# A change to a kernel

A Trainium2 kernel in raw Bass. Each change is traced through the code before it is run; then its result is given, and at the end why.

## The inputs

From the reference program:

~~~python
D_MODEL = 1024
BATCH = 1
SEQ = 1024
DEPTH = 1
CHUNK = 64
RET_HEADS = 8
RET_DQK = 64
RET_DV = 128
SB_HEADS = 8
SB_DH = 64
SB_BLOCK = 128
D_FF = 4 * D_MODEL
ROPE_BASE = 10000.0
EPS = 1e-6
RET_QK = RET_HEADS * RET_DQK
RET_V = RET_HEADS * RET_DV
SB_W = SB_HEADS * SB_DH
IN_SPLITS = (RET_QK, RET_QK, RET_V, RET_V, SB_W, SB_W, SB_W, D_MODEL, D_MODEL)
D_IN = 2 * RET_QK + 2 * RET_V + 3 * SB_W + 2 * D_MODEL
kernel_name = "hybrid_retention_stickbreaking_block"
_drawn_inputs = setup_inputs
def setup_inputs(seed: int = 0) -> dict:
    key = jax.random.key(seed)
    ks = jax.random.split(key, 18)
    nrm = jax.random.normal
    f32 = jnp.float32
    x = nrm(ks[0], (BATCH, SEQ, D_MODEL), f32)
    c = nrm(ks[1], (BATCH, D_MODEL), f32)
    offset = jax.random.randint(ks[2], (BATCH, 1), 0, 256, dtype=jnp.int32) * CHUNK
    positions = (offset + jnp.arange(SEQ, dtype=jnp.int32)[None, :]).astype(jnp.int32)
    ada_w = nrm(ks[3], (DEPTH, D_MODEL, 6 * D_MODEL), f32) * D_MODEL ** -0.5
    ada_b = 0.01 * nrm(ks[4], (DEPTH, 6 * D_MODEL), f32)
    pre_mix_g = 1.0 + 0.02 * nrm(ks[5], (DEPTH, D_MODEL), f32)
    post_mix_g = 1.0 + 0.02 * nrm(ks[6], (DEPTH, D_MODEL), f32)
    pre_ffn_g = 1.0 + 0.02 * nrm(ks[7], (DEPTH, D_MODEL), f32)
    post_ffn_g = 1.0 + 0.02 * nrm(ks[8], (DEPTH, D_MODEL), f32)
    w_in = nrm(ks[9], (DEPTH, D_MODEL, D_IN), f32) * D_MODEL ** -0.5
    ret_gn_g = 1.0 + 0.02 * nrm(ks[10], (DEPTH, RET_V), f32)
    w_ret_branch = nrm(ks[11], (DEPTH, RET_V, D_MODEL), f32) * RET_V ** -0.5
    w_sb_branch = nrm(ks[12], (DEPTH, SB_W, D_MODEL), f32) * SB_W ** -0.5
    w_out = nrm(ks[13], (DEPTH, D_MODEL, D_MODEL), f32) * D_MODEL ** -0.5
    w_ff1 = nrm(ks[14], (DEPTH, D_MODEL, D_FF), f32) * D_MODEL ** -0.5
    w_ff2 = nrm(ks[15], (DEPTH, D_FF, D_MODEL), f32) * D_FF ** -0.5
    return {"x": x, "c": c, "positions": positions, "ada_w": ada_w, "ada_b": ada_b,
            "pre_mix_g": pre_mix_g, "post_mix_g": post_mix_g, "pre_ffn_g": pre_ffn_g,
            "post_ffn_g": post_ffn_g, "w_in": w_in, "ret_gn_g": ret_gn_g,
            "w_ret_branch": w_ret_branch, "w_sb_branch": w_sb_branch, "w_out": w_out,
            "w_ff1": w_ff1, "w_ff2": w_ff2}
def setup_inputs(seed=0):
    import zlib
    import numpy as np
    out = dict(_drawn_inputs(seed))
    spreads = {}
    factors = {'ada_b': 3.199,
     'pre_mix_g': 3.441,
     'post_mix_g': 4.805,
     'pre_ffn_g': 53.121,
     'post_ffn_g': 81.11,
     'ret_gn_g': 60.729}
    for name, (base, spread) in spreads.items():
        noise = np.random.default_rng([zlib.crc32(name.encode()), seed]).standard_normal(out[name].shape)
        drawn = base * np.exp(spread * noise) if base else spread * noise
        out[name] = __import__('jax').numpy.asarray(drawn.astype(out[name].dtype))
    for name, factor in factors.items():
        out[name] = (out[name] * factor).astype(out[name].dtype)
    return out
~~~

## The kernel

This version passes the check below. Parts that the changes do not touch are left out, as marked.

~~~python
import math
from contextlib import ExitStack
import numpy as np
import concourse.bass as bass
from concourse import mybir
P = 128
D = 1024
S = 1024
T = S // P
KC = D // P
HALF = 512
CHUNK = 64
# ... lines 13 to 17 left out
RAW = PIECE // 2
# ... lines 19 to 57 left out
MIX = [(c, slice(0, S)) for c in range(6)] + [(c, slice(th * HALF, (th + 1) * HALF)) for th in range(2) for c in (6, 7)]
UNITS = tuple(u for i in range(T) for u in ([(i, 0, i + 1, True)] if i < 4 else [(i, i - 3, i + 1, True), (i, 0, i - 3, False)]))
N_UNITS = len(UNITS)
ALL_UNITS = 4 * N_UNITS
# ... lines 62 to 103 left out
        self.add, self.first, self.per = it * per, self.n, per
# ... lines 105 to 107 left out
def build_block(nc, x, wstream, ada, ada_rows, smalls, pos, ident, maskd, dprime, adab, postg, out, m1_dram, mods, x2_dram):
# ... lines 109 to 112 left out
    with ctx:
# ... lines 114 to 120 left out
        id_f = sb("id_f", [P, P], f32)
# ... lines 122 to 158 left out
        with ExitStack() as c:
# ... lines 160 to 164 left out
            vs = sb("vs", [P, 2, T, 2, P], f32, c)
            aT = sb("aT", [P, 2, HALF], f32, c)
            sg = sb("sg", [P, 2, 2, HALF], f32, c)
# ... lines 168 to 209 left out
        ps = ctx.enter_context(nc.psum_tensor("ps", [P, 8, HALF], f32))
        pg = ps[:, 0:4, :]
        px = ps[:, 4:8, :]
# ... lines 213 to 219 left out
        def ada_bank(v, hv):
            return px[0:1, (0, 2, 0, 0)[v] + hv, :]
# ... lines 222 to 241 left out
        z_done, sg_done, scan_done, a_done = sem("z_done"), sem("sg_done"), sem("scan_done"), sem("a_done")
        at_tr, at_ready, av_done = sem("at_tr"), sem("at_ready"), sem("av_done")
# ... lines 244 to 335 left out
        def _(pool):
            def piece(n, use, slot, free):
                if free is not None:
                    pool.wait_ge(gemm_done, free)
                for h in range(2):
                    part = slice(h * RAW, (h + 1) * RAW)
                    pool.wait_ge(raw_full[h], 16 * use)
                    nc.gpsimd.tensor_tensor(w_hi[:, slot, part], raw[:, h, :], zero[:, 0:1].broadcast_to([P, RAW]), ALU.add).then_inc(w_split, 1)
                    pool.wait_ge(w_split, 4 * n + 2 * h + 1)
                    nc.gpsimd.tensor_tensor(w_lo[:, slot, part], raw[:, h, :], w_hi[:, slot, part].bitcast(f32),
# ... lines 346 to 348 left out
            for n in range(PC_GATE + 2):
                for h in range(2):
                    part = slice(h * RAW, (h + 1) * RAW)
                    pool.wait_ge(stick_whi, 2 * n + h + 1)
                    nc.gpsimd.tensor_tensor(w_lo[:, n % 2, part], raw[:, h, :], w_hi[:, n % 2, part].bitcast(f32),
# ... lines 354 to 366 left out
            for j in range(5, OUT_G):
                for h in range(2):
                    part = slice(h * RAW, (h + 1) * RAW)
                    pool.wait_ge(out_whi, 2 * (j - 5) + h + 1)
                    nc.gpsimd.tensor_tensor(w_lo[:, j % 2, part], raw[:, h, :], w_hi[:, j % 2, part].bitcast(f32),
# ... lines 372 to 417 left out
        def _(pe):
# ... lines 419 to 433 left out
                         lambda k: tuple(w[:, slot, k * cols + m * P:k * cols + (m + 1) * P] for w in (w_hi, w_lo)),
                         lambda k: (xh[:, k, th * HALF:(th + 1) * HALF], xl[:, k, th * HALF:(th + 1) * HALF]),
                         chunks)
                    if after:
                        after(j)
            def piece_N(n, slot, xh, xl, free, chunks=KC, cols=256, after=None, tiles=range(T), bank=lambda t: pg[:, t % 4, 0:256], ready=None):
                pe.wait_ge(w_split, 4 * n + 4)
                for t in tiles:
                    if free(t) is not None:
                        pe.wait_ge(*free(t))
                    tile(bank(t),
                         lambda k: (xh[:, k, t * P:(t + 1) * P], xl[:, k, t * P:(t + 1) * P]),
                         lambda k: tuple(w[:, slot, k * cols:(k + 1) * cols] for w in (w_hi, w_lo)),
                         chunks, ready=ready if t == tiles[0] else None)
                    if after:
                        after(t)
            pe.sem_inc(gemm_done, 1)
            pe.wait_ge(masks_in, 32)
            pe.wait_ge(dve_own, 1)
            def x_transposed(u):
                th, c = divmod(u, KC)
                if u in (0, 8):
                    pe.wait_ge(n1_x, 4 * (th + 1))
                if u in (6, 7):
                    pe.wait_ge(n1_split, 2 * (u - 5))
                if u >= 11:
                    pe.wait_ge(n1_split, 2 * (u - 2))
                for q in range(4):
                    last = nc.tensor.transpose(chunk_bank(u)[:, q * P:(q + 1) * P],
                                               x_slot(4 * th + q)[:, c * P:(c + 1) * P], id_f[:, :])
                last.then_inc(n1_tr, 1)
            def ada_columns(v, rows_, vector, start, stop):
                for c in range(KC):
                    last = nc.tensor.matmul(ps[:, 0, v * KC + c:v * KC + c + 1], rows_[:, c * P:(c + 1) * P], vector,
                                            start=(start and c == 0), stop=stop, skip_group_check=True)
                return last
            def ada_slice(n):
                v, k = divmod(n, ADA_V)
                if n == 2:
                    pe.wait_ge(c_ready, 2)
                pe.wait_ge(ada_in[n // 2 if n < 15 else 8], 16)
                return ada_columns(v, ada_s[:, n, :], silu_c[:, k:k + 1], n == 2, False)
            def ada_summed(v):
                pe.wait_ge(ada_sum, 7 if v == 0 else 14)
                return ada_columns(v, sg[:, v, :, :].rearrange("p h n -> p (h n)"), ones[:, 0:1], False, True)
            ada_slice(2)
            for u in range(6):
                x_transposed(u)
            ada_summed(0)
            ada_slice(10)
            ada_summed(1).then_inc(ada_mm, 1)
            def passes(outp, hi, lo, r_hi_, r_lo_, start, stop):
                nc.tensor.matmul(outp, hi, r_hi_, start=start, stop=False)
                nc.tensor.matmul(outp, hi, r_lo_, start=False, stop=False)
                return nc.tensor.matmul(outp, lo, r_hi_, start=False, stop=stop)
            def scores(U):
                G, k = divmod(U, N_UNITS)
                i, b0, b1, diagonal = UNITS[k]
                w = (b1 - b0) * P
                if k in (0, 4):
                    pe.wait_ge(qk_low, LOW_AFTER[TILE_AT["k", G, k // 4] + 1])
                if U:
                    pe.wait_ge(sg_done, 4 * U - 2)
                hi, lo = qk_hi[G % 2], qk_lo[G % 2]
                for n, (a, b) in enumerate(((hi, hi), (lo, hi), (hi, lo))):
                    for h in range(2):
                        rows_ = slice(64 * h, 64 * h + 64)
                        last = nc.tensor.matmul(z_bank(2 * U + h, w), a[rows_, 0, i * P:(i + 1) * P], b[rows_, 1, b0 * P:b1 * P],
                                                start=(n == 0), stop=(n == 2 and not diagonal))
                        if n == 2 and not diagonal:
                            last.then_inc(z_done, 1)
                if diagonal:
                    for h in range(2):
                        nc.tensor.matmul(z_bank(2 * U + h, w)[:, w - P:w], id_b[:, :], msk_b[:, :], start=False, stop=True).then_inc(z_done, 1)
            def weights_transposed(U):
                _, b0, b1, _ = UNITS[U % N_UNITS]
# ... lines 510 to 518 stand in the diff
                i, b0, b1, _ = UNITS[k]
                g, sub = divmod(G, 2)
                I = T * G + i
                pe.wait_ge(at_ready, U + 1)
                if sub == 0 and k in FIRST_UNIT:
                    pe.wait_ge(ev_act, EA_STICK + TILE_AT["v", g, i] + 1)
                if k in FIRST_UNIT and I:
                    pe.wait_ge(sbt_ready, I)
                for b in range(b0, b1):
                    for h in range(2):
                        half = slice(h * SB_DH, (h + 1) * SB_DH)
                        last = nc.tensor.matmul(px[half, 2, 0:P], vs[:, g, b, sub, half],
                                                aT[:, h, (b - b0) * P:(b - b0 + 1) * P],
                                                start=(k in FIRST_UNIT and b == b0), stop=(k in LAST_UNIT and b == b1 - 1))
                if k in LAST_UNIT:
                    last.then_inc(av_done, 1)
            def stick_tile(n, k0=0, k1=KC):
                kind, at, tok = STICK_TILE[n]
                piece = 3 * (at // 2) + 2 * (at % 2) if kind in "qk" else 3 * at + 1 if kind == "v" else PC_GATE
                slot = piece % 2
                if k0 == 0:
                    pe.wait_ge(w_split, 4 * piece + 4)
                    if n >= 4:
                        pe.wait_ge(*((ev_act, EA_STICK + n - 1) if STICK_TILE[n - 2][0] in "va" else (qk_low, LOW_AFTER[n - 1])))
                for k in range(k0, k1):
                    if kind == "v":
                        l, r_ = ((a[:, k, tok * P:(tok + 1) * P] for a in (a_hi, a_lo)), (w[:, slot, k * 256:(k + 1) * 256] for w in (w_hi, w_lo)))
                    else:
                        m, th = ("qk".index(kind), tok) if kind in "qk" else TT[tok]
                        l, r_ = ((w[:, slot, k * 256 + m * P:k * 256 + (m + 1) * P] for w in (w_hi, w_lo)),
                                 (a[:, k, th * HALF:(th + 1) * HALF] for a in (a_hi, a_lo)))
                    last = passes(tile_bank(n)[:, 0:256 if kind == "v" else HALF], *l, *r_, k == 0, k == KC - 1)
                if k1 == KC:
                    last.then_inc(gemm_done, 1)
            def gate_tile(j):
                m, th = TT[j]
                pe.wait_ge(w_split, 4 * (PC_GATE + 1) + 4)
                if j < 3:
                    pe.wait_ge(sg_done, 4 * ALL_UNITS - 4 + 2 * j)
                else:
                    pe.wait_ge(ev_act, EA_GATE + 3)
                tile(pg[:, j, :], lambda k: tuple(w[:, 1, k * 256 + m * P:k * 256 + (m + 1) * P] for w in (w_hi, w_lo)),
                     lambda k: tuple(a[:, k, th * HALF:(th + 1) * HALF] for a in (a_hi, a_lo)), KC)
            for k in range(KC):
                pe.wait_ge(n1_split, 2 * (k + 1))
                stick_tile(0, k, k + 1)
                stick_tile(1, k, k + 1)
                if k < 2:
                    x_transposed(6 + k)
            for u in CHUNKS_AFTER[1]:
                x_transposed(u)
            for U in range(ALL_UNITS + 2):
                if U == 2:
                    pe.wait_ge(n1_split, 32)
                if U >= 2:
                    weights_transposed(U - 2)
                if U < ALL_UNITS:
                    scores(U)
                for n, k0, k1 in STICK_BESIDE.get(U, ()):
                    stick_tile(n, k0, k1)
                    for u in CHUNKS_AFTER.get(n, ()):
                        x_transposed(u)
                if U >= ALL_UNITS:
                    gate_tile(U - ALL_UNITS)
                if U >= 2:
                    times_v(U - 2)
            def ada_row(v):
                pe.wait_ge(ada_acc, 8 * v + 8)
                if v == 3:
                    pe.wait_ge(ada_ev, 2 + 2 * v)
                for hv in range(2):
                    last = nc.tensor.matmul(ada_bank(v, hv), ones[:, 0:1], acc[:, v, hv, :], start=True, stop=True)
                last.then_inc(ada_mm, 1)
            for g in range(GATE_G):
                ea, ev = EA_GATE + 8 * g, EV_GATE + 8 * g
                n = PC_GATE + 3 * g
                if g:
                    piece_T(n, g % 2, a_hi, a_lo, lambda j: (ev_dve, ev - 3 + j))
                    ada_row(1)
                    piece_T(n + 1, 1 - g % 2, a_hi, a_lo, lambda j: (ev_act, ea + j + 1))
                    ada_row(2)
                else:
                    gate_tile(2)
                    gate_tile(3)
                    pe.wait_ge(sbt_split, 8)
                piece_T(n + 2, g % 2, sbt_hi, sbt_lo, lambda j: (ev_act, ea + j + 5) if j < 4 else (ev_dve, ev + j - 3),
                        chunks=4, cols=HALF, order=tuple((m, th) for m in range(4) for th in range(2)))
                ada_row(3 * g)
            def ret_group(g, sub, it):
                ea, ev = EA_RET + 8 * g, EV_RET + 12 * g
                n = PC_RET + 3 * g
                def qk_transposed(i):
# ... lines 611 to 613 left out
                    for m in range(2):
                        last = nc.tensor.transpose(px[:, i % 2, m * P:(m + 1) * P], qk[:, i, m * P:(m + 1) * P], id_f[:, :])
# ... lines 616 to 620 left out
                piece_N(n, sub, a_hi, a_lo, lambda t: None if t < 2 else (ev_dve, ev - 5 + t) if t < 6 else (ev_dve, ev + t - 5),
                        after=before, bank=qk_bank)
                piece_N(n + 1, 1 - sub, a_hi, a_lo,
# ... lines 624 to 630 left out
                def g_steps(lo, hi):
                    for step in range(lo, hi):
                        (m, th), k = TT[step // KC], step % KC
                        out_ = pg[:, step // KC, :]
                        (wh, wl), (xh, xl) = ((a[:, sub, k * 256 + m * P:k * 256 + (m + 1) * P] for a in (w_hi, w_lo)),
# ... lines 636 to 644 left out
                for i in range(T):
# ... lines 646 to 655 left out
                    for h in range(2):
                        e = slice(h * RET_DV, (h + 1) * RET_DV)
                        last = nc.tensor.matmul(o_banks[:, h, :], st_sb[:, i % 2, h, :], vr[:, i, e], start=True, stop=(i == 0))
                    if i:
                        for h in range(2):
                            e = slice(h * RET_DV, (h + 1) * RET_DV)
# ... lines 662 to 669 left out
            def r_transposed(g, u):
                th, h = divmod(u, 2)
# ... lines 672 to 674 left out
                for q in range(4):
                    last = nc.tensor.transpose(px[:, u % 2, q * P:(q + 1) * P],
                                               qk[:, 4 * th + q, h * P:(h + 1) * P], id_f[:, :])
# ... lines 678 to 685 left out
            piece_T(PC_MERGE + 1, 1, r_hi, r_lo, lambda j: None, banks=px)
            with pe.Fori(1, MERGE_G) as g:
                piece_T(PC_MERGE + 2 * g, 0, a_hi, a_lo, lambda j: (ev_act, EA_MERGE + 4 * g - 3 + j))
                piece_T(PC_MERGE + 2 * g + 1, 1, r_hi, r_lo, lambda j: (ev_dve, EV_MERGE + 4 * g - 3 + j), banks=px)
            def h2_transposed(u):
                th, c = divmod(u, KC)
# ... lines 692 to 694 left out
                for q in range(4):
                    src = xb[:, q, c * P:(c + 1) * P] if th else x_lo[:, 2 * q + c // 4, (c % 4) * P:(c % 4 + 1) * P]
                    last = nc.tensor.transpose(px[:, u % 4, q * P:(q + 1) * P], src, id_f[:, :])
# ... lines 698 to 740 left out
            def ff_group(g):
# ... lines 742 to 744 left out
                product(g, P1, px, True, lambda t: None if first else (ff_ev, ev - FF_EVS + E_P2 + t + 1))
                product(g, P4, pg, True, lambda t: (ev_act, ea + 4 + t + 1))
                product(g, P6, px, False, lambda t: (ff_ev, ev + E_P1 + t + 1))
                product(g, P5, pg, True, lambda t: (ff_ev, ev + E_P4 + t + 1))
                product(g, P7, px, False, lambda t: (ff_ev, ev + E_P6 + t + 1))
                product(g, P3, pg, False, lambda t: (ff_ev, ev + E_P5 + t + 1))
                product(g, P2, px, True, lambda t: (ff_ev, ev + E_P7 + 2 * t + 2))
            def ff_last(g):
                ev = FF_EVS * g
                ff_hidden(g, H_TOKENS)
                for n in range(16):
                    t, d = divmod(n, 2)
# ... lines 757 to 763 left out
                    for k in range(4):
                        b, c = divmod(k, 2)
# ... lines 766 to 773 left out
                        else:
                            fh, fl = (f[:, c, (t - 4) * P:(t - 3) * P] for f in (f_last_hi, f_last_lo))
                        wh, wl = weight_half(2 * d + b, c)
                        nc.tensor.matmul(bank, fh, wh, start=(k == 0), stop=False)
                        nc.tensor.matmul(bank, fh, wl, start=False, stop=False)
                        last = nc.tensor.matmul(bank, fl, wh, start=False, stop=(k == 3))
                    last.then_inc(gemm_done, 1)
            ff_group(0)
            with pe.Fori(1, FF_G - 1) as g:
                ff_group(g)
            ff_last(FF_G - 1)
        @block.scalar
        def _(act):
            own = Steps(act, act_own)
            act.dma_start(id_f[:, :], ident[:, :]).then_inc(masks_in, 16)
            act.dma_start(msk_f[:, :], maskd[:, :]).then_inc(masks_in, 16)
            act.wait_ge(smalls_in, 32)
            nc.scalar.activation(silu_c[:, :], sm[:, C_C:C_C + KC], ACT.Sigmoid).then_inc(c_ready, 1)
            act.wait_ge(dve_own, 1)
            def piece_high(n, h):
                act.wait_ge(raw_full[h], 16 * (n + 1))
                nc.scalar.activation(w_hi[:, n % 2, h * RAW:(h + 1) * RAW], raw[:, h, :], ACT.Copy).then_inc(stick_whi, 1)
            piece_high(0, 0)
            piece_high(0, 1)
            def square_x(i):
                if i in (0, 2) or i >= 4:
                    act.wait_ge(x_rows_in[i // 2 if i < 4 else i - 2], 16)
                own(nc.scalar.activation(sq[:, :], x_slot(i), ACT.Square, scale=D ** -0.5, accum_out=tiny[:, i:i + 1]))
            def root_x(th):
                nc.scalar.activation(tiny[:, 16 + 4 * th:20 + 4 * th], tiny[:, 4 * th:4 * th + 4], ACT.Sqrt,
                                     bias=tiny[:, 91:92]).then_inc(n1_root, 1)
            def scale_x(u):
                c = u % KC
                act.wait_ge(n1_tr, u + 1)
                nc.scalar.activation(chunk_bank(u), chunk_bank(u), ACT.Identity, bias=shift1[:, c:c + 1],
                                     scale=scale1[:, c:c + 1]).then_inc(n1_sc, 1)
            for i in range(4):
                square_x(i)
            root_x(0)
            act.wait_ge(n1_recip, 1)
            for i in range(4):
                nc.scalar.activation(x_slot(i), x_slot(i), ACT.Copy, scale=tiny[:, 24 + i:25 + i]).then_inc(n1_x, 1)
            act.wait_ge(ang_ready, 2)
            nc.scalar.activation(sinT[:, :, :], ang[:, :, :], ACT.Sin).then_inc(trig_done, 1)
            nc.scalar.activation(cosT[:, :, :], angk[:, :, :], ACT.Sin, bias=tiny[:, 90:91], scale=-1.0).then_inc(trig_done, 1)
            piece_high(1, 0)
            piece_high(1, 1)
            act.wait_ge(ada_ev, 2)
            for u in range(KC):
                scale_x(u)
                if 2 <= u < 6:
                    square_x(u + 2)
            root_x(1)
            def high(n):
                kind, at, tok = STICK_TILE[n]
                bank = tile_bank(n)
                act.wait_ge(gemm_done, TL_STICK + n + 1)
                if kind == "v":
                    nc.scalar.activation(vs[:, at, tok, :, :].rearrange("p a d -> p (a d)"), bank[:, 0:256], ACT.Copy).then_inc(ev_act, 1)
                elif kind == "a":
                    m, th = TT[tok]
                    nc.scalar.activation(m1s[:, m, th * HALF:(th + 1) * HALF], bank, ACT.Sigmoid).then_inc(ev_act, 1)
                else:
                    nc.scalar.activation(qk_hi[at % 2][:, "qk".index(kind), tok * HALF:(tok + 1) * HALF], bank, ACT.Copy,
                                         scale=SB_DH ** -0.5 if kind == "q" else 1.0).then_inc(ev_act, 1)
            late = None
            high(0)
            high(1)
            for u in CHUNKS_AFTER[1]:
                scale_x(u)
            for U in range(ALL_UNITS + 3):
                if U >= 3 and (U - 3) % N_UNITS in LAST_UNIT:
                    G, k = divmod(U - 3, N_UNITS)
                    i = UNITS[k][0]
                    act.wait_ge(av_done, T * G + i + 1)
                    nc.scalar.activation(sbt_f[:, G, i * P:(i + 1) * P], px[:, 2, 0:P], ACT.Copy).then_inc(sbt_ready, 1)
                if 2 <= U < ALL_UNITS + 2:
                    _, b0, b1, _ = UNITS[(U - 2) % N_UNITS]
                    w = (b1 - b0) * P
                    act.wait_ge(at_tr, U - 1)
                    nc.scalar.activation(aT[:, :, 0:w], px[:, 0:2, 0:w], ACT.Copy).then_inc(at_ready, 1)
                if U < ALL_UNITS:
                    _, b0, b1, _ = UNITS[U % N_UNITS]
                    w = (b1 - b0) * P
                    for h in range(2):
                        z = z_bank(2 * U + h, w)
                        act.wait_ge(z_done, 2 * U + h + 1)
                        nc.scalar.activation(uu[:, U % 2, h, HALF - w:HALF], z, ACT.Sigmoid, scale=-1.0).then_inc(sg_done, 1)
                        nc.scalar.activation(sg[:, U % 2, h, 0:w], z, ACT.Sigmoid).then_inc(sg_done, 1)
                if late is not None:
                    piece_high(late, 1)
                    late = None
                for n, _, k1 in STICK_BESIDE.get(U, ()):
                    if k1 == KC:
                        high(n)
                        if n in SLOT_FREE:
                            piece_high(SLOT_FREE[n], 0)
                            late = SLOT_FREE[n]
                    for u in CHUNKS_AFTER.get(n, ()):
                        scale_x(u)
            def row_out(v):
                act.wait_ge(ada_mm, 1 + v + 1)
                for hv in range(2):
                    nc.scalar.activation(acc[0:1, v, hv, :], ada_bank(v, hv), ACT.Copy).then_inc(ada_ev, 1)
                act.wait_ge(ada_ev, 2 + 2 * v + 2)
                act.dma_start(mods[v:v + 1, :], acc[0:1, v, :, :].rearrange("p a n -> p (a n)")).then_inc(mods_out, 16)
            for g in range(GATE_G):
                for j in range(8):
                    if g == 0 and j < 4:
                        continue
                    m, th = TT[j % 4]
                    act.wait_ge(gemm_done, TL_GATE + GATE_TILES * g + j + 1)
                    nc.scalar.activation(m1s[:, 4 * g + 2 * (j // 4) + m, th * HALF:(th + 1) * HALF],
                                         pg[:, j % 4, :], ACT.Sigmoid).then_inc(ev_act, 1)
                    if g and j in (3, 7):
                        row_out(1 + j // 4)
                row_out(3 * g)
            act.wait_ge(mods_out, 16 * 4)
            with nc.allow_non_contiguous_dma(reason="two short vectors, one value per partition"):
                act.dma_start(scale2[:, :], mods[1, :].rearrange("(c p) -> p c", p=P)).then_inc(cols_in, 16)
                act.dma_start(shift2[:, :], mods[2, :].rearrange("(c p) -> p c", p=P)).then_inc(cols_in, 16)
            act.wait_ge(ev_dve, 8 * GATE_G)
            act.dma_start(m1_dram[:, :, :], m1s[:, :, :]).then_inc(m1_out, 16)
            def ret_group(g, sub):
                act.dma_start(dp[:, sub, :, :], dprime[ds(g, 1), :, :, :].rearrange("a p h n -> (a p) h n")).then_inc(dp_in[sub], 16)
                tl = TL_RET + RET_TILES * g
                for i in range(T):
                    act.wait_ge(gemm_done, tl + 8 + i + 1)
                    nc.scalar.activation(vr[:, i, :], pg[:, i % 4, 0:256], ACT.Copy).then_inc(ev_act, 1)
                    act.wait_ge(qk_tr, 8 * g + i + 1)
                    nc.scalar.activation(qkT[:, i, :], px[:, i % 2, 0:256], ACT.Copy).then_inc(qkT_ready, 1)
                for i in range(T):
                    act.wait_ge(o_done, 8 * g + i + 1)
                    nc.scalar.activation(qk[:, i, :].rearrange("p (h n) -> p h n", h=2),
                                         o_banks, ACT.Copy).then_inc(o_copied, 1)
                act.wait_ge(rvar_ready, 2 * g + 2)
                nc.scalar.activation(tiny[:, 48:64], tiny[:, 32:48], ACT.Sqrt).then_inc(rroot_done, 1)
                for j in range(4):
                    act.wait_ge(gemm_done, tl + 16 + j + 1)
                    if j >= 2:
                        act.wait_ge(ev_dve, EV_RET + 12 * g + 8 + j - 1)
                    nc.scalar.activation(wide[:, j % 2, :], pg[:, j % 4, :], ACT.Sigmoid).then_inc(sig_done, 1)
                for u in range(4):
                    th, h = divmod(u, 2)
                    act.wait_ge(r_gated, 4 * g + u + 1)
                    nc.scalar.activation(r_hi[:, ds(2 * g + h, 1), th * HALF:(th + 1) * HALF].rearrange("p a n -> p (a n)"),
                                         wide[:, u % 2, :], ACT.Copy).then_inc(r_hi_done, 1)
            with act.Fori(0, RET_G // 2) as it:
                for sub in range(2):
                    ret_group(2 * it + sub, sub)
            act.wait_ge(r_lo_done, 4 * RET_G)
            act.dma_start(m1[:, :, :], m1_dram[:, :, :]).then_inc(m1_in, 16)
            with act.Fori(0, MERGE_G) as g:
                for j in range(4):
                    act.wait_ge(gemm_done, TL_MERGE + MERGE_TILES * g + j + 1)
                    act.wait_ge(gl_mm, 4 * g + j + 1)
                    nc.scalar.activation(gate[:, j % 2, :], pg[:, j, :], ACT.Sigmoid).then_inc(ev_act, 1)
            act.wait_ge(gemm_done, TL_MERGE + MERGE_TILES * (MERGE_G - 1) + 4)
            for u, (c, cols) in enumerate(MIX):
# ... lines 933 to 952 left out
            def scale_h2(u):
                c = u % KC
                act.wait_ge(n2_tr, u + 1)
                nc.scalar.activation(px[:, u % 4, :], px[:, u % 4, :], ACT.Identity, bias=shift2[:, c:c + 1],
# ... lines 957 to 966 left out
            for e in range(OUT_TILES * OUT_G):
                p, q = divmod(e % 16, 4)
# ... lines 969 to 1008 left out
            def hidden(g, order, j):
                c, th = order[j]
                part = hid[:, c, th * HALF:(th + 1) * HALF]
                act.wait_ge(gemm_done, TL_FF + FF_TILES * g + j + 1)
                nc.scalar.activation(part, pg[:, j % 4, :], ACT.Relu).then_inc(ev_act, 1)
                act.wait_ge(ev_act, EA_FF + 8 * g + j + 1)
                nc.scalar.activation(part, part, ACT.Square).then_inc(ff_sq, 1)
# ... lines 1016 to 1097 left out
        def _(dve):
# ... lines 1099 to 1117 left out
            for bits in (6, 15, 24, 40):
                part = math.floor(rest * 2.0 ** bits) / 2.0 ** bits if bits < 40 else float(np.float32(rest))
                rest -= part
                own(V.scalar_tensor_tensor(ang[:, :, :], angk[:, :, :], -part, ang[:, :, :], ALU.mult, ALU.add))
# ... lines 1122 to 1126 left out
            V.tensor_copy(id_b[:, :], id_f[:, :])
# ... lines 1128 to 1132 left out
            for n in range(2 * ADA_V):
                if n in ADA_PE:
                    continue
                v, k = divmod(n, ADA_V)
                sums = sg[:, v, :, :].rearrange("p h n -> p (h n)")
# ... lines 1138 to 1141 left out
                    dve.wait_ge(ada_sum, done)
                    last = V.scalar_tensor_tensor(sums, ada_s[:, n, :], silu_c[:, k:k + 1], sums, ALU.mult, ALU.add)
                last.then_inc(ada_sum, 1)
                done += 1
                if n == 1:
                    recip_x(0)
            dve.wait_ge(ada_mm, 1)
            own(V.tensor_tensor(scale1[:, :], ps[:, 0, 0:KC], sm[:, C_ADAB + 8:C_ADAB + 16], ALU.add))
            V.scalar_tensor_tensor(scale1[:, :], scale1[:, :], 1.0, sm[:, C_PREMIX:C_PREMIX + KC], ALU.add, ALU.mult).then_inc(ada_ev, 1)
            V.tensor_tensor(shift1[:, :], ps[:, 0, KC:2 * KC], sm[:, C_ADAB:C_ADAB + 8], ALU.add).then_inc(ada_ev, 1)
            def split_x(u):
                th, c = divmod(u, KC)
                cols = slice(th * HALF, (th + 1) * HALF)
                dve.wait_ge(n1_sc, u + 1)
                V.tensor_copy(a_hi[:, c, cols], chunk_bank(u)).then_inc(n1_split, 1)
                dve.wait_ge(n1_split, 2 * u + 1)
                V.tensor_tensor(a_lo[:, c, cols], chunk_bank(u), a_hi[:, c, cols].bitcast(f32), ALU.subtract).then_inc(n1_split, 1)
            for u in range(KC):
                split_x(u)
            recip_x(1)
            dve.wait_ge(n1_recip, 2)
            for i in range(4, T):
                V.tensor_scalar(x_slot(i), x_slot(i), tiny[:, 24 + i:25 + i], None, ALU.mult).then_inc(n1_x, 1)
            def low(n):
                kind, at, tok = STICK_TILE[n]
                m, cols = "qk".index(kind), slice(tok * HALF, (tok + 1) * HALF)
                dve.wait_ge(ev_act, EA_STICK + n + 1)
                V.scalar_tensor_tensor(qk_lo[at % 2][:, m, cols], tile_bank(n), 1.0 if m else SB_DH ** -0.5,
                                       qk_hi[at % 2][:, m, cols].bitcast(f32), ALU.mult, ALU.subtract).then_inc(qk_low, 1)
            low(0)
            low(1)
            for u in CHUNKS_AFTER[1]:
                split_x(u)
            pads = 0
            for U in range(ALL_UNITS):
                G, k = divmod(U, N_UNITS)
                _, b0, b1, diagonal = UNITS[k]
                w, slot = (b1 - b0) * P, U % 2
                pad = uu[:, slot, :, HALF:HALF + 1]
                if k == 1 and G:
                    V.memset(pad, 1.0).then_inc(pad_set, 1)
                    pads += 1
                if pads:
                    dve.wait_ge(pad_set, pads)
                for h in range(2):
                    run = uu[:, slot, h, HALF - w:HALF if diagonal else HALF + 1][:, ::-1]
                    dve.wait_ge(sg_done, 4 * U + 2 * h + 1)
                    V.tensor_tensor_scan(run, run, run, 1.0, ALU.mult, ALU.bypass).then_inc(scan_done, 1)
                dve.wait_ge(scan_done, 2 * U + 2)
                if k not in LAST_UNIT:
                    V.tensor_copy(uu[:, 1, :, HALF:HALF + 1], uu[:, 0, :, 0:1]).then_inc(pad_set, 1)
                    pads += 1
                dve.wait_ge(sg_done, 4 * U + 4)
                V.tensor_tensor(sg[:, slot, :, 0:w], sg[:, slot, :, 0:w], uu[:, slot, :, HALF - w + 1:HALF + 1], ALU.mult).then_inc(a_done, 1)
                for n, _, k1 in STICK_BESIDE.get(U, ()):
                    if k1 == KC and STICK_TILE[n][0] in "qk":
                        low(n)
                    for u in CHUNKS_AFTER.get(n, ()):
                        split_x(u)
            dve.wait_ge(sbt_ready, 4 * T)
            for G in range(4):
                V.tensor_copy(sbt_hi[:, G, :], sbt_f[:, G, :]).then_inc(sbt_split, 1)
                dve.wait_ge(sbt_split, 2 * G + 1)
                V.tensor_tensor(sbt_lo[:, G, :], sbt_f[:, G, :], sbt_hi[:, G, :].bitcast(f32), ALU.subtract).then_inc(sbt_split, 1)
            def ada_step(m):
                v, hv, n = m // 8, m // 4 % 2, m % 4
                sums, slot = acc[:, v, hv, :], m % ADA_RING
                dve.wait_ge(ada_row_in[slot], 16 * (m // ADA_RING + 1))
                for e in range(2):
                    k = 2 * n + e
                    part = ada_r[:, slot, e * HALF:(e + 1) * HALF]
                    if e:
                        dve.wait_ge(ada_half, m + 1)
                    elif n:
                        dve.wait_ge(ada_acc, m)
                    if k == 0:
                        last = V.tensor_scalar(sums, part, silu_c[:, 0:1], None, ALU.mult)
                    else:
                        last = V.scalar_tensor_tensor(sums, part, silu_c[:, k:k + 1], sums, ALU.mult, ALU.add)
                    last.then_inc((ada_half, ada_acc)[e], 1)
            dve.wait_ge(at_tr, ALL_UNITS)
            for g in range(GATE_G):
                for m in range(12, 28) if g else range(4):
                    ada_step(m)
                for j in range(8):
                    m, th = divmod(j, 2)
                    dst = m1s[:, 4 * g + m, th * HALF:(th + 1) * HALF]
                    dve.wait_ge(gemm_done, TL_GATE + GATE_TILES * g + 8 + j + 1)
                    dve.wait_ge(ev_act, EA_GATE + 8 * g + 8)
                    V.tensor_tensor(dst, pg[:, j % 4, :], dst, ALU.mult).then_inc(ev_dve, 1)
                    if j < 4 or not g:
                        ada_step((28 if g else 4) + j)
            dve.wait_ge(mods_out, 16 * 4)
            def ret_group(g, sub, it):
                tl, ev = TL_RET + RET_TILES * g, EV_RET + 12 * g
                def psum4(i):
                    return qk_bank(i).rearrange("p (a h d) -> p a h d", a=4, h=2)
                for i in range(T):
                    dve.wait_ge(gemm_done, tl + i + 1)
                    dst = qk[:, i, :].rearrange("p (a h d) -> p a h d", a=4, h=2)
                    tmp = rtmp[:, :].rearrange("p (a h d) -> p a h d", a=4, h=2)
                    cos = cosT[:, i:i + 1, :].unsqueeze(1).broadcast_to([P, 4, 2, 32])
                    sin = sinT[:, i:i + 1, :].unsqueeze(1).broadcast_to([P, 4, 2, 32])
                    V.tensor_tensor(dst, psum4(i), cos, ALU.mult)
                    V.tensor_tensor(tmp, psum4(i)[:, :, ::-1, :], sin, ALU.mult).then_inc(ev_dve, 1)
                    dve.wait_ge(ev_dve, ev + i + 1)
                    V.tensor_tensor(dst[:, :, 0, :], dst[:, :, 0, :], tmp[:, :, 0, :], ALU.subtract)
                    V.tensor_tensor(dst[:, :, 1, :], dst[:, :, 1, :], tmp[:, :, 1, :], ALU.add).then_inc(rot_done, 1)
                    dve.wait_ge(rot_done, 8 * g + i + 1)
                for i in range(T):
                    dve.wait_ge(qk_tr, 8 * g + i + 1)
                    for h in range(2):
                        part = qk[:, i, P + 64 * h:P + 64 * h + 64]
                        last = V.tensor_scalar(part, part, sm[:, ds(C_KDEC + 2 * g + h, 1)], None, ALU.mult)
                    last.then_inc(kdec_done, 1)
                st6 = rtmp[:, 0:96].rearrange("p (h i c) -> p h i c", h=2, i=T)
                mv = rtmp[:, 96:128].rearrange("p (h i c) -> p h i c", h=2, i=T)
                dev = rtmp[:, 128:144].rearrange("p (h i) -> p h i", h=2)
                def stats(i):
                    dve.wait_ge(o_copied, 8 * g + i + 1)
                    for h in range(2):
                        last = V.bn_stats(st6[:, h, i, :], qk[:, i, h * P:(h + 1) * P])
                    return last
                dve.wait_ge(dp_in[sub], 16 * (it + 1))
                for i in range(T):
                    dve.wait_ge(s_done, 8 * g + i + 1)
                    if i >= 2:
                        dve.wait_ge(o_done, 8 * g + i - 1)
                    V.tensor_tensor(st_sb[:, i % 2, :, :], s_banks, dp[:, sub, :, :], ALU.mult).then_inc(st_ready, 1)
                    if i < T - 1:
                        dve.wait_ge(kv_done, 7 * g + i + 1)
                        if i == 0:
                            V.tensor_copy(state[:, 0, :], kv_bank).then_inc(state_done, 1)
                        else:
                            dve.wait_ge(state_done, 7 * g + i)
                            if i >= 2:
                                dve.wait_ge(o_done, 8 * g + i)
                            V.scalar_tensor_tensor(state[:, i % 2, :], state[:, (i - 1) % 2, :], sm[:, ds(C_CHUNK + g, 1)], kv_bank,
                                                   ALU.mult, ALU.add).then_inc(state_done, 1)
                    if i:
                        stats(i - 1)
                last = stats(T - 1)
                own(last)
                V.tensor_tensor(mv[:, :, :, 0], st6[:, :, :, 1], st6[:, :, :, 4], ALU.add)
                V.tensor_tensor(dev, st6[:, :, :, 1], st6[:, :, :, 4], ALU.subtract)
                own(V.tensor_tensor(mv[:, :, :, 1], st6[:, :, :, 2], st6[:, :, :, 5], ALU.add))
                V.tensor_scalar(mv[:, :, :, 0], mv[:, :, :, 0], 0.5, None, ALU.mult)
                own(V.scalar_tensor_tensor(dev, dev, 0.25, dev, ALU.mult, ALU.mult))
                own(V.scalar_tensor_tensor(mv[:, :, :, 1], mv[:, :, :, 1], 1.0 / RET_DV, dev, ALU.mult, ALU.add))
                for h in range(2):
                    V.tensor_scalar(tiny[:, 32 + 8 * h:40 + 8 * h], mv[:, h, :, 1], sm[:, ds(C_ROW2 + 2 * g + h, 1)], EPS,
                                    ALU.mult, ALU.add).then_inc(rvar_ready, 1)
                dve.wait_ge(rroot_done, g + 1)
                own(V.reciprocal(tiny[:, 64:80], tiny[:, 48:64]))
                for h in range(2):
                    last = V.tensor_scalar(tiny[:, 64 + 8 * h:72 + 8 * h], tiny[:, 64 + 8 * h:72 + 8 * h],
                                           sm[:, ds(C_ROW + 2 * g + h, 1)], None, ALU.mult)
                own(last)
                for i in range(T):
                    for h in range(2):
                        part = qk[:, i, h * P:(h + 1) * P]
                        V.tensor_scalar(part, part, mv[:, h, i, 0:1], tiny[:, 64 + 8 * h + i:65 + 8 * h + i],
# ... lines 1304 to 1309 left out
                def low(u):
                    th, h = divmod(u, 2)
                    cols = slice(th * HALF, (th + 1) * HALF)
# ... lines 1313 to 1316 left out
                for u in range(4):
                    th, h = divmod(u, 2)
# ... lines 1319 to 1323 left out
                    V.tensor_tensor(wide[:, u % 2, :], px[:, u % 2, :], gT[:, h, th * HALF:(th + 1) * HALF], ALU.mult).then_inc(r_gated, 1)
# ... lines 1325 to 1328 left out
            with dve.Fori(0, RET_G // 2) as it:
                own.enter(it, 12)
                for sub in range(2):
                    ret_group(2 * it + sub, sub, it)
            own.leave(RET_G // 2)
            def merge(g, after=None):
                for j in range(4):
                    m, th = TT[j]
                    cols = slice(th * HALF, (th + 1) * HALF)
# ... lines 1338 to 1340 left out
                    V.tensor_tensor(gate[:, j % 2, :], px[:, j, :], gate[:, j % 2, :], ALU.mult).then_inc(ev_dve, 1)
# ... lines 1342 to 1379 left out
            def split_h2(u):
                th, c = divmod(u, KC)
                cols = slice(th * HALF, (th + 1) * HALF)
                dve.wait_ge(n2_sc, u + 1)
                V.tensor_copy(r_hi[:, c, cols], px[:, u % 4, :]).then_inc(n2_split, 1)
                dve.wait_ge(n2_split, 2 * u + 1)
                V.tensor_tensor(r_lo[:, c, cols], px[:, u % 4, :], r_hi[:, c, cols].bitcast(f32), ALU.subtract).then_inc(n2_split, 1)
# ... lines 1387 to 1403 left out
            def ff_group(g):
# ... lines 1405 to 1434 left out
                for t in range(4):
                    evict(P1, t, px[:, t, :], 0, 0, ALU.add, ev)
# ... lines 1437 to 1442 left out
                for t in range(4):
                    evict(P6, t, px[:, t, :], 0, 1, ALU.add, ev)
# ... lines 1445 to 1448 left out
                for t in range(4):
                    evict(P7, t, px[:, t, :], 1, 0, ALU.add, ev + E_P4 + t + 1)
                    evict(P7, t, px[:, t, :], 1, 1, ALU.add, ev + E_P5 + t + 1)
                for t in range(4):
                    evict(P3, t, pg[:, t, :], 0, 1, ALU.add, ev + E_P6 + t + 1)
                for t in range(4):
                    evict(P2, t, px[:, t, :], 0, 0, ALU.add, ev + E_P1 + t + 1)
                dve.wait_ge(ff_ev, ev + FF_EVS)
            def ff_last(g):
# ... lines 1458 to 1462 left out
                for n in range(16):
                    t, d = divmod(n, 2)
# ... lines 1465 to 1474 left out
def weight_pieces(w_in, w_ret, w_sb, w_out, w_ff1, w_ff2):
    at = dict(zip(("qr", "kr", "vr", "gr", "qs", "ks", "vs", "ar", "as"), np.cumsum((0,) + IN_SPLITS[:-1])))
# ... lines 1477 to 1481 left out
    ps = []
    for g in range(STICK_G):
        a, b = 256 * g, 256 * g + 128
        ps += [tall(w_in, (at["qs"] + a, 128), (at["ks"] + a, 128)), tall(w_in, (at["vs"] + a, 256)),
# ... lines 1486 to 1505 left out
    row = np.exp((n[:, None] + 1) * lg[None, :])
    same = n[:, None] // CHUNK == n[None, :] // CHUNK
# ... lines 1508 to 1521 left out
    dp, kdec, row2, row, chunk = decay_tables()
# ... lines 1523 to 1551 left out
~~~

## The check

Each version is built for the chip and then run in the instruction-level simulator with its race detector on. The run must end, and the outputs must be finite and agree with the reference within bounds. A version can fail by a data race, a semaphore race, a deadlock, NaN or inf, wrong values, a read of memory that it has not written, or a refusal by the build. The simulator fills memory that was never written with NaN and refuses most reads of bytes that still belong to an earlier tile.

## Change 1, to the kernel above

~~~diff
--- before.py
+++ after.py
@@ -510,9 +510,10 @@
                 pe.wait_ge(a_done, U + 1)
                 if U:
                     pe.wait_ge(at_ready, U)
-                for h in range(2):
-                    for b in range(b1 - b0):
-                        last = nc.tensor.transpose(px[:, h, b * P:(b + 1) * P], sg[:, U % 2, h, b * P:(b + 1) * P], id_f[:, :])
+                for b in range(b1 - b0):
+                    for h, r in ((0, 0), (1, 1), (0, 1), (1, 0)):
+                        part = slice(64 * r, 64 * r + 64)
+                        last = nc.tensor.transpose(px[:, h, b * P + 64 * r:b * P + 64 * r + 64], sg[part, U % 2, h, b * P:(b + 1) * P], id_f[part, part])
                 last.then_inc(at_tr, 1)
             def times_v(U):
                 G, k = divmod(U, N_UNITS)
~~~

### Trace

1. The diff has one hunk, in `weights_transposed`. The old loop ran h over b with one 128x128 transpose each. The new one runs b outside and the pairs (h, r) = (0,0), (1,1), (0,1), (1,0) inside. Each pair transposes 64 partitions of `sg` into 64 columns of `px[:, h]`. It touches `sg`, `id_f` and `px` banks 0 and 1 (banks 4 and 5 of `ps`). `at_tr` is still incremented once, on the last instruction.

2. Shapes. For r=1, the input `sg[64:128, U % 2, h, b*P:(b+1)*P]` is [64,128], and `id_f[64:128, 64:128]` is a 64x64 identity starting on the same partition. The result in.T @ identity is [128,64], as is `px[:, h, b*P+64:b*P+128]`. All operands are f32. The operands are legal and agree in size.

3. Values. The old result was px[j, h, b*128+q] = sg[q, h, b*128+j]. The new one gives q in 0..63 with r=0 and q in 64..127 with r=1. For each b the four pairs cover both h and both r, so no column is missed or written twice. With width 1 (U=0, b1-b0=1) there are four transposes. With width 4 there are sixteen, the last ending at column 512. That is one full 2 KiB bank per h and nothing past it, so the values are right if every write lands.

4. Could the flags of one half destroy the other? Starting a transpose clears written-bits over the bank, not data, and nothing accumulates into these two banks here. ScalarE reads data only. That question closes on the PSUM page's description of `first_mm`.

5. Semaphores. `pe.wait_ge(a_done, U + 1)` covers the `sg` write by VectorE; `pe.wait_ge(at_ready, U)` covers ScalarE's read of `px[:, 0:2, 0:w]` for the previous unit. Both still stand before all the new instructions. For U=0 the second is skipped, as before. `id_f` is loaded before `masks_in` reaches 32, which PE waited for at the start.

6. Does one increment still cover all of them? The final instruction is (h=1, r=0) of the last b, and the one before is (0,1) on the other row half. The Trainium skill's page "TensorE: Matmul & The Clock Gate" states that matmuls complete in program order, so a single increment on the last one is sound. `act.wait_ge(at_tr, U - 1)` then sees finished data. No count moves: `at_tr` still gains 1 per unit, and `dve.wait_ge(at_tr, ALL_UNITS)` is met.

7. Which part of the array does each instruction occupy? K=64 at partition 0 uses row groups 0-1, and K=64 at partition 64 uses row groups 2-3. The old K=128 form used all rows, so there was only one row tile. Now there are two row tiles in one tiling mode.

8. Banks by row tile, for b=0: (0,0) is row tile 0 into bank 4; (1,1) is row tile 64 into bank 5; (0,1) is row tile 64 into bank 4; (1,0) is row tile 0 into bank 5. Bank 4 thus gets writes from both row tiles, all four quadrants, 64 fp32 columns each. Bank 5 does too. Disjoint columns do not help: the PSUM page of the Trainium skill says two TensorE writes from different row tiles into one bank and quadrant collide with error 1004 from 4 columns up, and that software must synchronise them.

9. Does the interleaving close it? Neighbours (0,0) and (1,1) use different banks, as do (0,1) and (1,0). The middle pair (1,1), (0,1) share row tile 64. Between (0,0) and (0,1) stands only (1,1), on the other row tile with no semaphore. Queue order and in-order completion suggest the writes scarcely meet in time, but completion order does not make (0,1) start after (0,0) has finished. Nothing explicit orders them.

10. Comparison with `scores`: there `rows_ = slice(64 * h, ...)` pairs with `z_bank(2 * U + h, w)`, so row tile h writes its own bank during the split products. The following `id_b` matmul spans all rows. The new code does not keep that separation.

11. Neighbours on PE: `scores(U-1)` and `times_v` write z banks and `px` bank 2, not these two. The body of `z_bank` is left out; its relation to these banks is unchanged.

12. Weighing: shapes, coverage, counts and cross-engine waits hold. The one open fault is two row tiles writing one PSUM bank without a wait, present from the first unit. The alternating order may keep it apart in time, so a pass remains possible. The forecast is a PSUM bank conflict reported as a race at the first transposes.

Verdict before the run: it fails with a data race (chance of passing: 40 in 100).

### Result

The version failed with a data race.

~~~text
PsumBankConflict: PSUM bank conflict (core 0): PE WRITE(ps) and the earlier PE WRITE(ps) both use PSUM bank 4, partitions 0-31, and nothing orders them: the earlier instruction is PE instruction #257 and engine PE is only synchronized with PE instructions through #200. PSUM collision: two Tensor Engine matmuls from different row tiles (stationary operands at SBUF partitions 0 and 64, tiling mode 64x128) write the same PSUM bank quadrant (partitions 0-127 and 0-127) without ordering. The PE array runs different row tiles of one tiling mode concurrently; on trn2 this is NRT error 1004 (PSUM_COLLISION) at 4 or more fp32 columns per matmul and silently wrong sums at 1-2 columns.
Prior Instruction I-1082 :  PE Matmult wait:S[a_done]>=1 out=[dt.float32@ps_set+2048:[[4096, 128], [1, 64]]] in=[dt.float32@id_f_set:[[128, 64], [1, 64]], dt.float32@sg_set:[[2048, 64], [1, 128]]] start_tensor_calc=True stop_tensor_calc=True is_transpose=True tile_size=(64, 128) tile_position=(0, 0) 
Current Instruction I-1084 :  PE Matmult out=[dt.float32@ps_set+2112:[[4096, 128], [1, 64]]] in=[dt.float32@id_f_set+8256:[[128, 64], [1, 64]], dt.float32@sg_set+131072:[[2048, 64], [1, 128]]] start_tensor_calc=True stop_tensor_calc=True is_transpose=True tile_size=(64, 128) tile_position=(64, 0) 
~~~

## Trying a fix

Step 8 found it. `I-1082` is (h, r) = (0, 0) at offset 2048, row tile 0; `I-1084` is (0, 1) at offset 2112, row tile 64. Both write bank 4. Giving bank r only to row half r removes the meeting without a wait between halves; ScalarE's copy then restores the head order.

~~~diff
--- before.py
+++ after.py
@@ -514,5 +514,5 @@
                     for h, r in ((0, 0), (1, 1), (0, 1), (1, 0)):
                         part = slice(64 * r, 64 * r + 64)
-                        last = nc.tensor.transpose(px[:, h, b * P + 64 * r:b * P + 64 * r + 64], sg[part, U % 2, h, b * P:(b + 1) * P], id_f[part, part])
+                        last = nc.tensor.transpose(px[:, r, b * P + 64 * h:b * P + 64 * h + 64], sg[part, U % 2, h, b * P:(b + 1) * P], id_f[part, part])
                 last.then_inc(at_tr, 1)
             def times_v(U):
@@ -853,5 +853,8 @@
                     w = (b1 - b0) * P
                     act.wait_ge(at_tr, U - 1)
-                    nc.scalar.activation(aT[:, :, 0:w], px[:, 0:2, 0:w], ACT.Copy).then_inc(at_ready, 1)
+                    for r in range(2):
+                        last = nc.scalar.activation(aT[:, :, 0:w].rearrange("p h (b r q) -> p h b r q", r=2, q=64)[:, :, :, r, :],
+                                                    px[:, r, 0:w].rearrange("p (b h q) -> p h b q", h=2, q=64), ACT.Copy)
+                    last.then_inc(at_ready, 1)
                 if U < ALL_UNITS:
                     _, b0, b1, _ = UNITS[U % N_UNITS]
~~~

Row tile 0 now writes only bank 4 and row tile 64 only bank 5. Each bank still fills columns 0 to w, at most 512. The two copies take [128, 2, b, 64] views and put half r back at `b * P + 64 * r`, so `times_v` sees the old layout. `at_ready` still gains one per unit, after the second copy. The risks are the three free dimensions of the copy and the single increment covering both copies and both row tiles; they look modest. Chance of passing: 85 in 100.

The patched version passed the check.

The run confirms the patch: no bank conflict, right values and one `at_ready` per unit; it was not run on a chip. It cures the fault without an added wait. "Row tile 0 now writes only bank 4" holds for these transposes alone, since `scores` also uses row tile 0 for z banks. It keeps the 64-row split and gives up ScalarE's single copy per unit. No other printed place shows the slip.

## Why change 1 failed

The deciding rule is on the Trainium skill's PSUM page and in the message: TensorE writes from different row tiles of one tiling mode into one bank and quadrant must be ordered by software. The passing kernel used 128-row transposes here, hence a single row tile. The hazard is real on a chip: error 1004 is measured at 4 or more columns, and each piece here has 64. Whether this order overlaps in time was not run.

The trace in hindsight. The forecast was right. Steps 8 and 9 decided it and hold: step 8 listed the row tile and bank of each pair, and step 9 noted that no wait separates (0,0) from (0,1). Steps 10 and 11 rest partly on `z_bank`, whose body is left out, so the banks that `scores` writes stay unproved by the print. Step 9's suggestion that the writes "scarcely meet in time" was a guess; the first result shows that queue order does not satisfy the checker, but not how the writes fall on silicon. The single increment of step 6 was kept in the patched version, which passed. Two slips in the trace did not bear on the outcome. In step 3 the last transpose issued at width 4, (1, 0) of b = 3, ends at column 448; it is the r = 1 pieces of that b that reach column 512. In step 11 the neighbours are misnamed: the loop issues `scores(U + 1)` before `weights_transposed(U)` and `scores(U + 2)` after it, not `scores(U-1)`. No second fault showed.

To carry over. When a full-height TensorE transpose or matmul is split by operand partitions, list the row tile and PSUM bank of every piece: two row tiles of one tiling mode may not write one bank and quadrant unless synchronisation orders the writes, even at disjoint columns and with alternating issue order.
